# Expert-row loading with one DMA per block, filler matmuls on the TensorEngine around the router, and a later low-part split for one expert weight slab

A Trainium2 kernel in raw Bass, reviewed for correctness before it was run.

## The reference

~~~python
import math
import jax, jax.numpy as jnp
from jax import lax
import numpy as np
D_MODEL = 1024
BATCH = 1
SEQ = 512
DEPTH = 1
D_A = D_MODEL
CONV_A_WIDTH = 3
D_R = (D_MODEL * 5) // 4
N_RG_BLOCKS = 10
RG_BLOCK = D_R // N_RG_BLOCKS
CONV_R_WIDTH = 4
RG_C = 8.0
SPLITS = (D_A, 2 * D_A, 3 * D_A, 3 * D_A + D_R, 3 * D_A + 2 * D_R, 3 * D_A + 2 * D_R + D_MODEL)
D_IN = 3 * D_A + 2 * D_R + 2 * D_MODEL
N_EXPERTS = 16
N_GROUPS = 4
EXPERTS_PER_GROUP = N_EXPERTS // N_GROUPS
TOP_K = 2
D_FF_EXPERT = D_MODEL // 2
DN_ALPHA = (2.0 * DEPTH) ** 0.25
DN_BETA = (8.0 * DEPTH) ** -0.25
LN_EPS = 1e-5
kernel_name = 'hybrid_conv_rglru_grouped_moe_deepnorm'
def layer_norm(x, g, b):
    xf = x.astype(jnp.float32)
    mu = jnp.mean(xf, axis=-1, keepdims=True)
    var = jnp.mean(jnp.square(xf - mu), axis=-1, keepdims=True)
    return ((xf - mu) * lax.rsqrt(var + LN_EPS) * g.astype(jnp.float32) + b.astype(jnp.float32)).astype(x.dtype)
def causal_dwconv(u, w):
    k_width = w.shape[0]
    s = u.shape[1]
    up = jnp.pad(u, ((0, 0), (k_width - 1, 0), (0, 0)))
    y = up[:, 0:s] * w[0]
    for k in range(1, k_width):
        y = y + up[:, k:k + s] * w[k]
    return y
def linear_recurrence(a, b):
    def combine(left, right):
        a_l, b_l = left
        a_r, b_r = right
        return a_r * a_l, a_r * b_l + b_r
    _, h = lax.associative_scan(combine, (a, b), axis=1)
    return h
def block_diag(u, w, bias):
    bsz, s, _ = u.shape
    ub = u.reshape(bsz, s, N_RG_BLOCKS, RG_BLOCK)
    return (jnp.einsum('bshi,hij->bshj', ub, w) + bias).reshape(bsz, s, D_R)
def shared_group_router(xt, w_router, b_router):
    logits = xt.astype(jnp.float32) @ w_router.astype(jnp.float32) + b_router.astype(jnp.float32)
    probs = jax.nn.softmax(logits, axis=-1)
    probs_g = probs.reshape(-1, N_GROUPS, EXPERTS_PER_GROUP)
    group_score = jnp.sum(lax.top_k(probs_g, TOP_K)[0], axis=-1)
    g_sel = jnp.argmax(group_score, axis=-1)
    in_group = jnp.take_along_axis(probs_g, g_sel[:, None, None], axis=1)[:, 0]
    vals, local = lax.top_k(in_group, TOP_K)
    vals = vals / jnp.sum(vals, axis=-1, keepdims=True)
    idx = g_sel[:, None] * EXPERTS_PER_GROUP + local
    return jnp.sum(jax.nn.one_hot(idx, N_EXPERTS, dtype=jnp.float32) * vals[..., None], axis=1)
def grouped_moe(x, w_router, b_router, w_gate, w_up, w_down):
    bsz, s, d = x.shape
    xt = x.reshape(bsz * s, d)
    gates = shared_group_router(xt, w_router, b_router).astype(x.dtype)
    out = jnp.zeros_like(xt)
    for e in range(N_EXPERTS):
        h = jax.nn.silu(xt @ w_gate[e]) * (xt @ w_up[e])
        out = out + gates[:, e:e + 1] * (h @ w_down[e])
    return out.reshape(bsz, s, d)
def setup_inputs(seed: int = 0) -> dict:
    key = jax.random.key(seed)
    ks = jax.random.split(key, 24)
    def nrm(k, shape, scale):
        return jax.random.normal(k, shape, jnp.float32) * scale
    u = jax.random.uniform(ks[10], (DEPTH, D_R), jnp.float32, minval=0.9, maxval=0.999)
    p = u ** (1.0 / RG_C)
    rg_lambda = jnp.log(p) - jnp.log1p(-p)
    return {
        'x': nrm(ks[0], (BATCH, SEQ, D_MODEL), 1.0),
        'w_in': nrm(ks[1], (DEPTH, D_MODEL, D_IN), D_MODEL ** -0.5),
        'conv_a_w': nrm(ks[2], (DEPTH, CONV_A_WIDTH, D_A), CONV_A_WIDTH ** -0.5),
        'w_branch_a': nrm(ks[3], (DEPTH, D_A, D_MODEL), DN_BETA * D_A ** -0.5),
        'conv_r_w': nrm(ks[4], (DEPTH, CONV_R_WIDTH, D_R), CONV_R_WIDTH ** -0.5),
        'conv_r_b': nrm(ks[5], (DEPTH, D_R), 0.01),
        'w_rg_a': nrm(ks[6], (DEPTH, N_RG_BLOCKS, RG_BLOCK, RG_BLOCK), RG_BLOCK ** -0.5),
        'b_rg_a': nrm(ks[7], (DEPTH, N_RG_BLOCKS, RG_BLOCK), 0.01),
        'w_rg_x': nrm(ks[8], (DEPTH, N_RG_BLOCKS, RG_BLOCK, RG_BLOCK), RG_BLOCK ** -0.5),
        'b_rg_x': nrm(ks[9], (DEPTH, N_RG_BLOCKS, RG_BLOCK), 0.01),
        'rg_lambda': rg_lambda,
        'w_branch_r': nrm(ks[11], (DEPTH, D_R, D_MODEL), DN_BETA * D_R ** -0.5),
        'w_out': nrm(ks[12], (DEPTH, D_MODEL, D_MODEL), DN_BETA * D_MODEL ** -0.5),
        'ln1_g': 1.0 + nrm(ks[13], (DEPTH, D_MODEL), 0.02),
        'ln1_b': nrm(ks[14], (DEPTH, D_MODEL), 0.02),
        'w_router': nrm(ks[15], (D_MODEL, N_EXPERTS), D_MODEL ** -0.5),
        'b_router': nrm(ks[16], (N_EXPERTS,), 0.01),
        'w_exp_gate': nrm(ks[17], (DEPTH, N_EXPERTS, D_MODEL, D_FF_EXPERT), D_MODEL ** -0.5),
        'w_exp_up': nrm(ks[18], (DEPTH, N_EXPERTS, D_MODEL, D_FF_EXPERT), D_MODEL ** -0.5),
        'w_exp_down': nrm(ks[19], (DEPTH, N_EXPERTS, D_FF_EXPERT, D_MODEL), DN_BETA * D_FF_EXPERT ** -0.5),
        'ln2_g': 1.0 + nrm(ks[20], (DEPTH, D_MODEL), 0.02),
        'ln2_b': nrm(ks[21], (DEPTH, D_MODEL), 0.02),
    }
def reference(x, w_in, conv_a_w, w_branch_a, conv_r_w, conv_r_b, w_rg_a, b_rg_a, w_rg_x, b_rg_x,
              rg_lambda, w_branch_r, w_out, ln1_g, ln1_b, w_router, b_router,
              w_exp_gate, w_exp_up, w_exp_down, ln2_g, ln2_b):
    for l in range(DEPTH):
        z = x @ w_in[l]
        h_a, b_a, c_a, x_r, y_r, g_a, g_r = jnp.split(z, SPLITS, axis=-1)
        ya = (b_a * causal_dwconv(c_a * h_a, conv_a_w[l])) @ w_branch_a[l]
        xc = causal_dwconv(x_r, conv_r_w[l]) + conv_r_b[l]
        r_gate = jax.nn.sigmoid(block_diag(xc, w_rg_a[l], b_rg_a[l]))
        i_gate = jax.nn.sigmoid(block_diag(xc, w_rg_x[l], b_rg_x[l]))
        log_a = -RG_C * r_gate.astype(jnp.float32) * jax.nn.softplus(-rg_lambda[l].astype(jnp.float32))
        a_t = jnp.exp(log_a)
        b_t = jnp.sqrt(-jnp.expm1(2.0 * log_a)) * (i_gate * xc).astype(jnp.float32)
        h_r = linear_recurrence(a_t, b_t).astype(x.dtype)
        yr = (h_r * jax.nn.gelu(y_r)) @ w_branch_r[l]
        merged = jax.nn.sigmoid(g_a) * ya + jax.nn.sigmoid(g_r) * yr
        x = layer_norm(DN_ALPHA * x + merged @ w_out[l], ln1_g[l], ln1_b[l])
        moe = grouped_moe(x, w_router, b_router, w_exp_gate[l], w_exp_up[l], w_exp_down[l])
        x = layer_norm(DN_ALPHA * x + moe, ln2_g[l], ln2_b[l])
    return x
_drawn_inputs = setup_inputs
def setup_inputs(seed=0):
    import zlib
    import numpy as np
    out = dict(_drawn_inputs(seed))
    spreads = {}
    factors = {'b_rg_a': 84.043, 'b_rg_x': 32.393, 'ln2_g': 25.722, 'ln2_b': 23.947, 'conv_r_b': 2.717}
    for name, (base, spread) in spreads.items():
        noise = np.random.default_rng([zlib.crc32(name.encode()), seed]).standard_normal(out[name].shape)
        drawn = base * np.exp(spread * noise) if base else spread * noise
        out[name] = __import__('jax').numpy.asarray(drawn.astype(out[name].dtype))
    for name, factor in factors.items():
        out[name] = (out[name] * factor).astype(out[name].dtype)
    return out
~~~

## The kernel before

This version passed the check below.

Parts that the change does not touch are left out, as marked.

~~~python
from contextlib import ExitStack
import concourse.bass as bass
from concourse import mybir
P = 128
F32 = mybir.dt.float32
F32R = mybir.dt.float32r
BF16 = mybir.dt.bfloat16
I32 = mybir.dt.int32
U32 = mybir.dt.uint32
ACT = mybir.ActivationFunctionType
ALU = mybir.AluOpType
AX = mybir.AxisListType.X
ds = bass.ds
KIB = 1024
LN_EPS = 1e-5
GELU_A = 0.044715
GELU_S = 2.0 * 0.7978845608028654
class Chain:
    def __init__(self, eng, sem):
        self.eng, self.sem, self.n = eng, sem, 0
    def link(self, ins):
        ins.then_inc(self.sem, 1)
# ... lines 23 to 30 left out
def trunk_moe(nc, x, w_in, conv_a_w, w_branch_a, conv_r_w, conv_r_b, w_rg_a, b_rg_a, w_rg_x, b_rg_x,
              rg_lambda, w_branch_r, w_out, ln1_g, ln1_b, w_router, b_router,
              w_exp_gate, w_exp_up, w_exp_down, ln2_g, ln2_b, out):
    _, S, D = x.shape
    DR = conv_r_b.shape[1]
    NE, DF = w_exp_gate.shape[1], w_exp_gate.shape[3]
    GRP = 4
    NG = NE // GRP
    KD, KR, KF = D // P, DR // P, DF // P
    TT = S // P
    ALPHA = 2.0 ** 0.25
    BLOCKS = NE + (2 * S - 1) // (P + 1)
    ZEROS = 16 * (2 * BLOCKS - NE)
    assert (S, D, DR, NE, DF) == (512, 1024, 1280, 16, 512)
    COL_H, COL_B, COL_C = 0, D, 2 * D
    COL_XR, COL_YR = 3 * D, 3 * D + DR
    COL_GA, COL_GR = 3 * D + 2 * DR, 4 * D + 2 * DR
    N_XR = 0
    N_A = N_XR + KR
    N_BA = N_A + 3 * KD
    N_YR = N_BA + KD
    N_GA = N_YR + KR
    N_GR = N_GA + KD
    N_BR = N_GR + KD
    N_O = N_BR + KD
    HALVES = 2
    N_END = N_O + HALVES * KD
    SH = S // HALVES
# ... lines 59 to 64 left out
    xs = nc.dram_tensor("xs", (BLOCKS * P, D), F32, kind="Internal").ap()
    ys = nc.dram_tensor("ys", (BLOCKS * P, D), F32, kind="Internal").ap()
    with ExitStack() as ctx:
# ... lines 68 to 70 left out
        def sem(name):
            return ctx.enter_context(nc.semaphore(name))
# ... lines 73 to 105 left out
        wr = at("wr", 204, [P, KD, NE])
        decay = at("decay", 204.5, [P, 8, KR])
        brow = at("brow", 204.875, [P, NE])
        iota_e = at("iota_e", 204.9375, [P, NE])
        stat = at("stat", 206, [P, 48])
        gates = at("gates", 205.125, [P, 2, TT])
        dest = at("dest", 205.1875, [P, 2, TT], U32)
        ones_b = at("ones_b", 205.5, [P, P], BF16)
        before_b = at("before_b", 205.75, [P, P], BF16)
        slots = at("slots", 206.25, [P, P])
        alpha_i = at("alpha_i", 206.75, [P, P])
        plan = at("plan", 205.25, [P, 8], I32)
        full = at("full", 205.3125, [P, BLOCKS], I32)
        r16 = [at(f"r16_{i}", 154 + 0.25 * i, [P, TT, NE]) for i in range(20)]
        r4 = [at(f"r4_{i}", 159.5 + 0.0625 * i, [P, TT, NG]) for i in range(8)]
        r1 = [at(f"r1_{i}", 160 + 0.015625 * 2 * i, [P, TT]) for i in range(16)]
        sel = at("sel", 161, [P, TT, NE], BF16)
        r6 = at("r6", 161.25, [P, TT, NG, 6])
        onehot = at("onehot", 155.25, [P, 2, TT, NE])
        chosen = at("chosen", 155.75, [P, 2, TT, NE])
        rowsum = at("rowsum", 161.75, [P, 2, TT])
        x1T = at("x1T", 138, [P, TT, KD, P])
        ln1_gb = at("ln1_gb", 96, [P, 2, D])
        est = [at(f"est{s}", 8 * s, [P, 4, DF]) for s in range(6)]
        ehi = [at(f"ehi{s}", o, [P, 4, DF], F32R) for s, o in enumerate([48, 56, 64, 72, 108, 170])]
        elo = [at(f"elo{s}", o, [P, 4, DF], F32R) for s, o in enumerate([80, 88, 96, 116, 124, 178])]
        xe = at("xe", 138, [P, D])
        xe_hi = at("xe_hi", 142, [P, KD, P], F32R)
        xe_lo = at("xe_lo", 146, [P, KD, P], F32R)
# ... lines 135 to 143 left out
        pairs = [ctx.enter_context(nc.psum_tensor(f"ps{n}", [P, 2, S], F32)) for n in "CDAB"]
        psC = pairs[0:2]
        psA, psB = ([pair[:, i, :] for i in range(2)] for pair in pairs[2:4])
        ps6 = [psC[0][:, 0, :], psC[0][:, 1, :], psC[1][:, 0, :], psC[1][:, 1, :], psB[0], psB[1]]
        back_ps = [pairs[2], pairs[2], pairs[0], pairs[1]]
        x_landed = [sem(f"x_landed{t}") for t in range(TT)]
# ... lines 150 to 244 left out
        C_CA = lambda k, j: k * KD + j
        C_CR = lambda k, j: 3 * KD + k * KR + j
        C_CB = 3 * KD + 4 * KR
        C_BA, C_BX, C_LAM = C_CB + KR, C_CB + 2 * KR, C_CB + 3 * KR
        NROW = C_LAM + KR
        block = ctx.enter_context(nc.Block())
        def load_expert(sp, b, s, expert=None, again=False):
            if again or b > 0:
                if s < 4:
# ... lines 254 to 263 left out
            else:
                src = w.rearrange("(k p) n -> p k n", p=P)[:, :, (s - 4) * DF:(s - 3) * DF]
            sp.dma_start(est[s][:], src).then_inc(e_landed[s], 16)
        @block.sync
        def _(sp):
            for t in range(TT):
                sp.dma_start(x1[:, t, :], x2[t * P:(t + 1) * P, :]).then_inc(x_landed[t], 16)
            def load(N, p, src, K=KD):
                if not (isinstance(N, int) and N < 2):
                    sp.wait_ge(w_lo, N - 1)
                    sp.sem_inc(sp_step, 1)
                sp.dma_start(wst[p][:, 0:K, :], src).then_inc(w_landed[p], 16)
            def part(view, c0, j):
                if isinstance(j, int):
# ... lines 278 to 288 left out
            for src, n in ((conv_a_w[0].rearrange("k (j c) -> (k j) c", c=P), 3 * KD),
# ... lines 290 to 292 left out
                           (rg_lambda[0].rearrange("(j c) -> j c", c=P), KR)):
                sp.dma_start(rows[r:r + n, :], src).then_inc(rows_landed, 16)
                r += n
            load(1, 1, part(win_v, COL_XR, 1))
# ... lines 297 to 329 left out
                    load_expert(sp, 0, n // 2)
            for s in range(6):
                load_expert(sp, 1, s)
            for s in range(4):
                load_expert(sp, 2, s)
            with sp.Fori(3, NE) as b:
                for s in range(4):
                    load_expert(sp, b, s, again=True)
                for s in (4, 5):
                    load_expert(sp, b - 1, s, again=True)
            for s in (4, 5):
                load_expert(sp, NE - 1, s)
            sp.wait_ge(plan_done, 2)
            more = sp.value_load(plan[0:1, 7:8], min_val=0, max_val=BLOCKS - NE)
            with sp.If(more > 0):
                with sp.Fori(0, more) as i:
                    e = sp.value_load(plan[0:1, ds(i, 1)], min_val=0, max_val=NE - 1)
                    for s in range(6):
                        load_expert(sp, i + NE, s, expert=e, again=True)
            for n, v in enumerate((ln2_g, ln2_b)):
                sp.dma_start(ln2_gb[:, n, :], v.to_broadcast([P, D])).then_inc(ln2_landed, 16)
            for t in range(TT):
                sp.wait_ge(out_ready, t + 1)
                sp.dma_start(out2[t * P:(t + 1) * P, :], yg[:, 0, t, :]).then_inc(stored, 16)
            sp.wait_ge(stored, 16 * TT)
        @block.gpsimd
        def _(pool):
# ... lines 357 to 360 left out
            nc.gpsimd.iota(slots[:], pattern=[[1, P]], base=0, channel_multiplier=0,
                           allow_small_or_imprecise_dtypes=True).then_inc(pool_step, 1)
            pool.wait_ge(pool_step, 4)
            nc.gpsimd.affine_select(out=ident[:], in_=ones[:], compare_op=ALU.is_equal, fill=0.0,
                                    base=0, pattern=[[-1, P]], channel_multiplier=1).then_inc(masks, 1)
            nc.gpsimd.affine_select(out=before[:], in_=ones[:], compare_op=ALU.is_gt, fill=0.0,
                                    base=0, pattern=[[1, P]], channel_multiplier=-1).then_inc(masks, 1)
            pool.wait_ge(masks, 2)
            nc.gpsimd.tensor_copy(before_b[:], before[:]).then_inc(masks, 1)
            nc.gpsimd.tensor_copy(ones_b[:], ones[:]).then_inc(masks, 1)
            with pool.Fori(0, BLOCKS) as b:
                pool.wait_ge(tile_done, b + 1)
                pool.dma_start(xs[ds(b * P, P), :], zero[:]).then_inc(zero_done, 16)
            with pool.Fori(NE, BLOCKS) as b:
                pool.wait_ge(tile_done, b + (BLOCKS - NE + 1))
                pool.dma_start(ys[ds(b * P, P), :], zero[:]).then_inc(zero_done, 16)
            pool.wait_ge(zero_done, ZEROS)
            pool.wait_ge(dest_done, 1)
            for t in range(TT):
                for n in range(2):
                    pool.indirect_dma_start(
                        out=xs, out_offset=bass.IndirectOffsetOnAxis(ap=dest[:, n, t:t + 1], axis=0),
                        in_=x1[:, t, :], in_offset=None).then_inc(scat, 16)
            pool.wait_ge(scat, 16 * 2 * TT)
            PH = P // 2
            def rows_of(buf, b, r0, n):
                if isinstance(b, int):
                    return buf[b * P + r0:b * P + r0 + n, :]
                return buf[ds(b * P + r0, n), :]
            def load_rows(b, first=False):
                if not first:
                    pool.wait_ge(xe_t, b)
                    pool.wait_ge(xe_t, 2)
                pool.dma_start(xe[0:PH, :], rows_of(xs, b, 0, PH)).then_inc(xe_landed, 16)
                if first:
                    pool.dma_start(xe[PH:P, :], rows_of(xs, b, PH, PH)).then_inc(xe_landed, 16)
                else:
                    flag = pool.value_load(full[0:1, ds(b, 1)], min_val=0, max_val=1)
                    with pool.If(flag > 0):
                        pool.dma_start(xe[PH:P, :], rows_of(xs, b, PH, PH)).then_inc(xe_landed, 16)
                    with pool.If(flag < 1):
                        pool.dma_start(xe[PH:PH + 1, :], rows_of(xs, b, PH, 1)).then_inc(xe_landed, 16)
            load_rows(1, first=True)
            pool.wait_ge(plan_done, 2)
            with pool.Fori(2, NE) as b:
                load_rows(b)
            more = pool.value_load(plan[0:1, 7:8], min_val=0, max_val=BLOCKS - NE)
            with pool.If(more > 0):
                with pool.Fori(0, more) as i:
                    load_rows(i + NE)
            pool.wait_ge(all_stored, 1)
            for t in range(TT):
                for n in range(2):
                    pool.indirect_dma_start(
                        out=yg[:, n, t, :], out_offset=None, in_=ys,
                        in_offset=bass.IndirectOffsetOnAxis(ap=dest[:, n, t:t + 1], axis=0)
                    ).then_inc(got[t], 16)
        @block.tensor
        def _(pe):
# ... lines 420 to 427 left out
            pe.wait_ge(xt_lo, TT)
            pe.transpose(psB[0][:, 0:NROW], rows[0:NROW, :], ident[0:NROW, 0:NROW]).then_inc(chan_t, 1)
            def product(bank, stat, moving, K, ready=None):
                (s_hi, s_lo), (m_hi, m_lo) = stat, moving
                for k in range(K):
                    if ready is not None:
                        pe.wait_ge(ready, k + 1)
                    pe.matmul(bank, s_hi[:, k, :], m_hi[:, k, :], start=(k == 0), stop=False)
                    pe.matmul(bank, s_hi[:, k, :], m_lo[:, k, :], start=False, stop=False)
                    mm = pe.matmul(bank, s_lo[:, k, :], m_hi[:, k, :], start=False, stop=(k == K - 1))
                return mm
            def tile(N, p, bank, moving, K=KD, ready=None):
                pe.wait_ge(w_lo, N + 1)
                product(bank, (whi[p], wlo[p]), moving, K, ready).then_inc(tile_done, 1)
            def xr(j, p, first=False):
                if not first:
# ... lines 444 to 476 left out
            for N0, bank, moving, read, K in (
                    (N_BA, psA, (u_hi, u_lo), ya_done, KD),
                    (N_YR, psB, (xT_hi, xT_lo), y_sq, KD),
                    (N_GA, psA, (xT_hi, xT_lo), ga_read, KD),
                    (N_GR, psB, (xT_hi, xT_lo), gr_read, KD),
                    (N_BR, psA, (hg_hi, hg_lo), mf_done, KR)):
                if N0 == N_GA:
# ... lines 484 to 486 left out
                if N0 == N_BR:
                    pe.wait_ge(ga_read, KD)
                    pe.wait_ge(hg_l, KR)
                n = KR if N0 == N_YR else KD
                for p in range(2):
                    tile(N0 + p, p, bank[p], moving, K, ready=u_l if N0 + p == N_BA else None)
                    if N0 + p == N_BA:
                        pe.wait_ge(u_done, KD)
                with pe.Fori(1, n // 2) as i:
                    for p in range(2):
                        pe.wait_ge(read, 2 * i + (p - 1))
                        tile(2 * i + (N0 + p), p, bank[p], moving, K)
            def back(t):
                if t >= 2:
                    pe.wait_ge(res_done, t - 1)
                for k in range(KD):
                    mm = pe.transpose(psC[t % 2][:, k // 4, (k % 4) * P:(k % 4 + 1) * P],
                                      yT[:, k, t * P:(t + 1) * P], ident[:])
                mm.then_inc(y_t, 1)
            def x1_back(t):
                pe.wait_ge(x1_done, t + 1)
                if t == 1:
                    pe.wait_ge(x1T_done, 1)
                for k in range(KD):
                    mm = pe.transpose(back_ps[t][:, k // 4, (k % 4) * P:(k % 4 + 1) * P],
                                      x1[:, t, k * P:(k + 1) * P], ident[:])
                mm.then_inc(x1_t, 1)
            def router(t):
                pe.wait_ge(x1T_done, t + 1)
                for k in range(KD):
                    mm = pe.matmul(psB[0][:, t * NE:(t + 1) * NE], x1T[:, t, k, :], wr[:, k, :],
                                   start=(k == 0), stop=(k == KD - 1))
                mm.then_inc(logit_done, 1)
            pe.wait_ge(gr_read, KD)
            pe.wait_ge(small_landed, 32)
            for h in range(HALVES):
                half = [buf[:, :, h * SH:(h + 1) * SH] for buf in (mg_hi, mg_lo)]
                for j in range(KD):
                    n = h * KD + j
                    if n >= 2:
                        pe.wait_ge(yT_done, n - 1)
                    tile(N_O + n, n % 2, psB[n % 2][:, 0:SH], half, ready=mg_l if n == 0 else None)
                    if n == KD:
                        pe.wait_ge(yT_done, KD)
                        back(0)
                        back(1)
            pe.wait_ge(yT_done, HALVES * KD)
            back(2)
            back(3)
            x1_back(0)
            router(0)
            x1_back(1)
            router(1)
            x1_back(2)
            x1_back(3)
            router(2)
            router(3)
            pe.wait_ge(sel_done, 1)
            pe.wait_ge(masks, 4)
            for t in range(TT):
                for q in range(t):
                    pe.matmul(psB[1][:, t * NE:(t + 1) * NE], ones_b[:], sel[:, q, :],
                              start=(q == 0), stop=False)
                pe.matmul(psB[1][:, t * NE:(t + 1) * NE], before_b[:], sel[:, t, :], start=(t == 0), stop=True)
            for q in range(TT):
                mm = pe.matmul(psB[1][:, TT * NE:(TT + 1) * NE], ones_b[:], sel[:, q, :],
                               start=(q == 0), stop=(q == TT - 1))
            mm.then_inc(pos_done, 1)
            def rows_t(b):
                pe.wait_ge(xe_landed, b * 32)
                pe.wait_ge(xe_l, b)
                for k in range(KD):
                    mm = pe.transpose(psC[0][:, k // 4, (k % 4) * P:(k % 4 + 1) * P],
                                      xe[:, k * P:(k + 1) * P], ident[:])
                mm.then_inc(xe_t, 1)
            def gate_up(b, first=False):
                pe.wait_ge(xe_l, b + 1)
                for s in range(4):
                    if s % 2 == 0 and not first:
                        pe.wait_ge((silu_done, h_done)[s // 2], b)
                    pe.wait_ge(gu_lo, b * 4 + (s + 1))
                    for k in range(4):
                        q = 4 * (s % 2) + k
                        pe.matmul(psA[s // 2], xe_hi[:, q, :], ehi[s][:, k, :], start=(q == 0), stop=False)
                        pe.matmul(psA[s // 2], xe_hi[:, q, :], elo[s][:, k, :], start=False, stop=False)
                        mm = pe.matmul(psA[s // 2], xe_lo[:, q, :], ehi[s][:, k, :], start=False,
                                       stop=(q == KD - 1))
                    mm.then_inc(gu_used, 1)
# ... lines 575 to 581 left out
            def down(b, first=False):
                pe.wait_ge(h_l, b + 1)
                for s in range(2):
                    if not first:
                        pe.wait_ge(y_evac, b * 2 + (s - 1))
                    pe.wait_ge(d_lo, b * 2 + (s + 1))
                    for k in range(KF):
                        pe.matmul(psB[s], hT_hi[:, k, :], ehi[4 + s][:, k, :], start=(k == 0), stop=False)
                        pe.matmul(psB[s], hT_hi[:, k, :], elo[4 + s][:, k, :], start=False, stop=False)
                        mm = pe.matmul(psB[s], hT_lo[:, k, :], ehi[4 + s][:, k, :], start=False,
                                       stop=(k == KF - 1))
                    mm.then_inc(d_used, 1)
            pe.wait_ge(block0_done, 1)
            for k in range(KD):
                for t in range(TT):
                    mm = pe.matmul(psC[0][:, k // 4, (k % 4) * P:(k % 4 + 1) * P],
                                   x1[:, t, k * P:(k + 1) * P], block0[:, t, :],
                                   start=(t == 0), stop=(t == TT - 1))
            mm.then_inc(xe_t, 1)
            gate_up(0, first=True)
            rows_t(1)
            hidden_t(0, first=True)
            gate_up(1)
            rows_t(2)
            down(0, first=True)
            hidden_t(1)
            with pe.Fori(2, NE - 1) as b:
                gate_up(b)
                rows_t(b + 1)
                down(b - 1)
                hidden_t(b)
            gate_up(NE - 1)
            down(NE - 2)
            hidden_t(NE - 1)
            down(NE - 1)
            pe.wait_ge(plan_done, 2)
            more = pe.value_load(plan[0:1, 7:8], min_val=0, max_val=BLOCKS - NE)
            with pe.If(more > 0):
                with pe.Fori(0, more) as i:
                    rows_t(i + NE)
                    gate_up(i + NE)
                    hidden_t(i + NE)
                    down(i + NE)
            pe.wait_ge(diag_done, 1)
            for t in range(TT):
                if t == TT - 1:
                    pe.wait_ge(y_evac, (more + NE) * 2)
                for h in range(2):
# ... lines 630 to 638 left out
        def _(act):
            A = nc.scalar.activation
# ... lines 641 to 674 left out
            def sigmoids(j, p, first=False):
# ... lines 676 to 678 left out
                A(_tile(zbuf, j), psB[0], ACT.Sigmoid, bias=_col(chan, C_BA, j))
                A(ig[p][:], psB[1], ACT.Sigmoid, bias=_col(chan, C_BX, j)).then_inc(gate_done, 1)
            rg_round((0, 0), 0, first=True)
            rg_round((1, 0), 1, first=True)
# ... lines 683 to 697 left out
            QC = KR * S // 4
# ... lines 699 to 701 left out
            with act.Fori(0, KD // 2) as i:
                for q in range(2):
                    j, m = 2 * i + q, 3 * q
                    N = lambda n: (6 * i + (N_A + m + n), 3 * i + (N_A + m + n) // 2)
# ... lines 706 to 713 left out
                    if q == 0:
                        A(tf[:, ds(i * QC, QC)], zf[:, ds(i * QC, QC)], ACT.Tanh, scale=-0.5)
                        A(zf[:, ds(i * QC, QC)], zf[:, ds(i * QC, QC)], ACT.Exp).then_inc(a_done, 1)
                    hi(N(4), m % 2)
                    act.wait_ge(u_done, j + 1)
                    A(_tile(u_hi, j), tmp[3][:], ACT.Copy).then_inc(u_h, 1)
            act.wait_ge(zero_done, ZEROS)
            with act.Fori(0, KD // 2) as i:
                for p in range(2):
# ... lines 723 to 725 left out
                    if p == 0:
                        act.wait_ge(a_done, i + 1)
                        A(tf[:, ds(i * QC, QC)], tf[:, ds(i * QC, QC)], ACT.Sqrt).then_inc(sq_done, 1)
            act.wait_ge(bt_done, 4)
            with act.Fori(0, KR // 2) as i:
                for p in range(2):
                    j = 2 * i + p
                    act.wait_ge(tile_done, 2 * i + (N_YR + p + 1))
                    act.wait_ge(hg_done, 2 * i)
                    A(yr[p][:], psB[p], ACT.Copy).then_inc(y_sq, 1)
                    hi((2 * i + (N_YR + p + 2), i + (N_YR + p + 2) // 2), p)
                    act.wait_ge(y_q, j + 1)
# ... lines 738 to 751 left out
            def gr(i, last):
                for p in range(2):
                    act.wait_ge(tile_done, 2 * i + (N_GR + p + 1))
                    A(_tile(sgr, 2 * i + p), psB[p], ACT.Sigmoid).then_inc(gr_read, 1)
                    hi((2 * i + (N_GR + p + 2), i + (N_GR + p + 2) // 2), p, K=KR if last else KD)
            with act.Fori(0, KD // 2 - 1) as i:
# ... lines 758 to 767 left out
            def e_round(b, s, first=False):
                act.wait_ge(e_landed[s], b * 16 + 16)
                if not first:
                    if s < 4:
                        act.wait_ge(gu_used, b * 4 + (s - 3))
                    else:
                        act.wait_ge(d_used, b * 2 + (s - 5))
                A(ehi[s][:], est[s][:], ACT.Copy).then_inc(gu_hi if s < 4 else d_hi, 1)
            act.wait_ge(mg_l, KD)
            def x1_copy(t):
                act.wait_ge(x1_t, t + 1)
                A(x1T[:, t], back_ps[t][:].rearrange("p a (k c) -> p (a k) c", c=P), ACT.Copy).then_inc(x1T_done, 1)
            for n in range(HALVES * KD):
                N, h, j = N_O + n, n // KD, n % KD
                act.wait_ge(tile_done, N + 1)
                if N + 2 < N_END:
                    hi((N + 2, (N + 2) // 2), n % 2)
                A(yT[:, j, h * SH:(h + 1) * SH], psB[n % 2][:, 0:SH], ACT.Copy).then_inc(yT_done, 1)
                if n in (0, 1):
                    e_round(0, n, first=True)
# ... lines 788 to 820 left out
            def y_out(b, s, first=False):
                act.wait_ge(d_used, b * 2 + (s + 1))
                if not first:
                    act.wait_ge(y_stored, b * 16)
                A(yb[:, s * DF:(s + 1) * DF], psB[s], ACT.Copy).then_inc(y_evac, 1)
                if s == 1:
                    dst = ys[b * P:(b + 1) * P, :] if isinstance(b, int) else ys[ds(act.snap(b * P), P), :]
                    act.wait_ge(y_evac, b * 2 + 2)
                    act.dma_start(dst, yb[:]).then_inc(y_stored, 16)
# ... lines 830 to 842 left out
            turn(0, prev=False, first=True)
            turn(1, first_prev=True)
            with act.Fori(2, NE - 1) as b:
                turn(b)
            silu(NE - 1)
            e_round(NE - 1, 4)
            y_out(NE - 2, 0)
            hidden_round(NE - 1)
            e_round(NE - 1, 5)
            y_out(NE - 2, 1)
            for s in range(2):
                y_out(NE - 1, s)
            act.wait_ge(plan_done, 2)
            more = act.value_load(plan[0:1, 7:8], min_val=0, max_val=BLOCKS - NE)
            with act.If(more > 0):
                with act.Fori(0, more) as i:
                    b = i + NE
                    for s in range(4):
                        e_round(b, s)
                    rows_round(b)
                    silu(b)
                    for s in range(2):
                        e_round(b, 4 + s)
                    hidden_round(b)
                    for s in range(2):
# ... lines 868 to 873 left out
        def _(dve):
            V = nc.vector
# ... lines 876 to 887 left out
            dve.wait_ge(chan_t, 1)
            V.tensor_copy(chan[:, 0:NROW], psB[0][:, 0:NROW]).then_inc(chan_ready, 1)
            lo(1, 1)
            dve.wait_ge(decay_act, 2)
# ... lines 892 to 896 left out
            TERMS = 8
# ... lines 898 to 944 left out
            QC = KR * S // 4
# ... lines 946 to 948 left out
            def gated_conv(i):
                for q in range(2):
                    j, m = 2 * i + q, 3 * q
                    N = 6 * i + (N_A + m)
# ... lines 953 to 1016 left out
            def br(i, last):
                for p in range(2):
                    j = 2 * i + p
                    N = 2 * i + (N_BR + p)
# ... lines 1021 to 1030 left out
            lo(N_O + 1, 1)
            def e_rest(b, s):
                if s < 4:
                    dve.wait_ge(gu_hi, b * 4 + (s + 1))
                else:
                    dve.wait_ge(d_hi, b * 2 + (s - 3))
                V.tensor_tensor(elo[s][:], est[s][:], ehi[s][:], ALU.subtract).then_inc(gu_lo if s < 4 else d_lo, 1)
            def residual(t):
                dve.wait_ge(y_t, t + 1)
# ... lines 1040 to 1056 left out
            def rstd(u, n, count):
# ... lines 1058 to 1061 left out
                chain.link(V.tensor_tensor(s2, s2, s0, ALU.add))
                chain.link(V.tensor_scalar(s3, s2, 0.5, None, ALU.mult))
                chain.link(V.reciprocal(r0, s3))
            def scale_rows(row, src, u, gb, done):
                chain.link(V.scalar_tensor_tensor(row, src, stat[:, 24 + 2 * u:25 + 2 * u], gb[:, 0, :],
                                                  ALU.subtract, ALU.mult))
                V.scalar_tensor_tensor(row, row, stat[:, 38 + u:39 + u], gb[:, 1, :],
                                       ALU.mult, ALU.add).then_inc(done, 1)
            for n in range(HALVES * KD):
                if N_O + n + 2 < N_END:
                    lo(N_O + n + 2, n % 2)
                if n in (3, 4):
                    e_rest(0, n - 3)
                if n in (9, 10):
                    residual(n - 9)
# ... lines 1077 to 1082 left out
            rstd(0, 2, 1)
            for u in range(2):
                scale_rows(x1[:, u, :], x1[:, u, :], u, ln1_gb, x1_done)
            for u in range(2):
                residual(2 + u)
                dve.wait_ge(res_done, 3 + u)
                moments(_halves(x1[:, 2 + u, :], S), u)
            variance(0, 2, 8)
            rstd(0, 2, 2)
            for u in range(2):
                scale_rows(x1[:, 2 + u, :], x1[:, 2 + u, :], u, ln1_gb, x1_done)
            dve.wait_ge(x1_done, TT)
            for s in (2, 3, 4, 5):
                e_rest(0, s)
            dve.wait_ge(small_landed, 32)
            def b16(v):
                return v[:].unsqueeze(2).to_broadcast([P, TT, NE])
            def tt(o, a, b, op):
                chain.link(V.tensor_tensor(o, a, b, op))
            def red(o, a, op):
                chain.link(V.tensor_reduce(o, a, AX, op))
            k0, key = r1[3], r1[4]
            ex, iota3 = r16[1], iota_e[:].unsqueeze(1).to_broadcast([P, TT, NE])
            dve.wait_ge(logit_done, TT)
            tt(r16[0][:], psB[0][:, 0:TT * NE].rearrange("p (t e) -> p t e", e=NE),
               brow[:].unsqueeze(1).to_broadcast([P, TT, NE]), ALU.add)
            red(r1[0][:], r16[0][:], ALU.max)
# ... lines 1110 to 1149 left out
            dve.wait_ge(sel_done, 1)
            cnt, ext, inc, bb = (r16[n][:, 0, :] for n in (9, 10, 11, 12))
            pos, row = r16[13], r16[14]
            V.tensor_copy(pos[:], psB[1][:, 0:TT * NE].rearrange("p (t e) -> p t e", e=NE))
            dve.wait_ge(picked0, 1)
            V.tensor_scalar(key[:], k0[:], -1000.0, 1000.0, ALU.mult, ALU.add)
            chain.link(V.tensor_copy(cnt, psB[1][:, TT * NE:(TT + 1) * NE]))
            tt(key[:], key[:], pos[:, :, 0], ALU.add)
            for t in range(TT):
                ins = V.tensor_scalar(block0[:, t, :], slots[:], key[:, t:t + 1], None, ALU.is_equal)
            ins.then_inc(block0_done, 1)
            chain.link(V.tensor_scalar(ext, cnt, float(P), None, ALU.is_gt))
            for n in range(2, TT):
                chain.link(V.scalar_tensor_tensor(ext, cnt, float(n * P), ext, ALU.is_gt, ALU.add))
            chain.link(V.tensor_tensor_scan(inc, ones[:, 0:NE], ext, 0.0, ALU.mult, ALU.add))
            tt(bb, inc, ext, ALU.subtract)
            tt(bb, bb, iota_e[:], ALU.subtract)
            V.tensor_scalar(row[:], pos[:], float(P), None, ALU.is_ge)
            chain.link(V.tensor_scalar(bb, bb, float(P), float((NE - 1) * P), ALU.mult, ALU.add))
            tt(row[:], row[:], bb.unsqueeze(1).to_broadcast([P, TT, NE]), ALU.mult)
            tt(row[:], row[:], pos[:], ALU.add)
            chain.link(V.scalar_tensor_tensor(row[:], iota3, float(P), row[:], ALU.mult, ALU.add))
            for n in range(2):
                ins = V.tensor_tensor(chosen[:, n], onehot[:, n], row[:], ALU.mult)
            chain.link(ins)
            red(rowsum[:], chosen[:], ALU.add)
            V.tensor_copy(dest[:], rowsum[:]).then_inc(dest_done, 1)
            more_n = BLOCKS - NE
            below, owner = chosen[:].rearrange("p a t e -> p (a t) e")[:, 0:more_n], rowsum[:].rearrange("p a t -> p (a t)")[:, 0:more_n]
            dve.wait_ge(dest_done, 1)
            tt(below, inc.unsqueeze(1).to_broadcast([P, more_n, NE]),
               iota_e[:, 0:more_n].unsqueeze(2).to_broadcast([P, more_n, NE]), ALU.is_le)
            red(owner, below, ALU.add)
            chain.link(V.tensor_scalar(owner, owner, float(NE - 1), None, ALU.min))
            chain.link(V.tensor_copy(plan[:, 0:more_n], owner))
            chain.link(V.memset(full[:], 1))
            V.tensor_scalar(full[:, 0:NE], cnt, float(P // 2), None, ALU.is_gt).then_inc(plan_done, 1)
            V.tensor_copy(plan[:, 7:8], inc[:, NE - 1:NE]).then_inc(plan_done, 1)
            def rows_rest(b):
                dve.wait_ge(xe_h, b + 1)
                V.tensor_tensor(xe_lo[:], psC[0][:].rearrange("p a (k c) -> p (a k) c", c=P), xe_hi[:],
                                ALU.subtract).then_inc(xe_l, 1)
            def hidden(b, first=False):
                dve.wait_ge(silu_done, b + 1)
                dve.wait_ge(gu_used, b * 4 + 4)
                if not first:
                    dve.wait_ge(h_t, b)
                V.tensor_tensor(hb[:], sg[:], psA[1], ALU.mult).then_inc(h_done, 1)
            def hidden_rest(b):
                dve.wait_ge(h_h, b + 1)
                V.tensor_tensor(hT_lo[:], psC[1][:, 0, :].rearrange("p (k c) -> p k c", c=P), hT_hi[:],
                                ALU.subtract).then_inc(h_l, 1)
            rows_rest(0)
            def turn(b, prev=True, first=False):
                for s in range(3):
                    e_rest(b + 1, s)
                hidden(b, first)
                rows_rest(b + 1)
                e_rest(b + 1, 3)
                if prev:
                    e_rest(b, 4)
                    e_rest(b, 5)
                hidden_rest(b)
            turn(0, prev=False, first=True)
            with dve.Fori(1, NE - 1) as b:
                turn(b)
            hidden(NE - 1)
            e_rest(NE - 1, 4)
            hidden_rest(NE - 1)
            e_rest(NE - 1, 5)
            dve.wait_ge(plan_done, 2)
            more = dve.value_load(plan[0:1, 7:8], min_val=0, max_val=BLOCKS - NE)
            with dve.If(more > 0):
                with dve.Fori(0, more) as i:
                    b = i + NE
                    for s in range(4):
                        e_rest(b, s)
                    rows_rest(b)
                    hidden(b)
                    e_rest(b, 4)
                    e_rest(b, 5)
                    hidden_rest(b)
            for t in range(TT):
                for n in range(2):
                    V.tensor_scalar(diag[:, n, t, :], ident[:], gates[:, n, t:t + 1], None, ALU.mult)
            V.tensor_scalar(alpha_i[:], ident[:], ALPHA, None, ALU.mult).then_inc(diag_done, 1)
            dve.wait_ge(ln2_landed, 32)
            def summed(t):
# ... lines 1238 to 1246 left out
def _halves(row, S):
    return [row[:, h * S:(h + 1) * S] for h in range(2)]
def _std(act, count, var_done, std_done, stat, u, n):
    act.wait_ge(var_done, count + 1)
    act.activation(stat[:, 30 + u:30 + u + n], stat[:, 28 + u:28 + u + n], ACT.Sqrt).then_inc(std_done, 1)
def _tile(buf, j):
    if isinstance(j, int):
        return buf[:, j, :]
    return buf[:, ds(j, 1), :].rearrange("p a s -> p (a s)")
def _col(buf, c0, j):
    if isinstance(j, int):
        return buf[:, c0 + j:c0 + j + 1]
    return buf[:, ds(j + c0, 1)]
_INS = ["x", "w_in", "conv_a_w", "w_branch_a", "conv_r_w", "conv_r_b", "w_rg_a", "b_rg_a", "w_rg_x",
        "b_rg_x", "rg_lambda", "w_branch_r", "w_out", "ln1_g", "ln1_b", "w_router", "b_router",
        "w_exp_gate", "w_exp_up", "w_exp_down", "ln2_g", "ln2_b"]
def kernel(**inputs):
# ... lines 1264 to 1269 left out
    for name in _INS:
        a = _np.ascontiguousarray(inputs[name])
        arrays[f"in_{name}_dram"] = a
        args.append(nc.dram_tensor(f"in_{name}_dram", a.shape, _mybir.dt.from_np(a.dtype), kind="ExternalInput").ap())
    shape = inputs["x"].shape
    args.append(nc.dram_tensor("out_dram", shape, _mybir.dt.float32, kind="ExternalOutput").ap())
# ... lines 1276 to 1279 left out
~~~

## The change

The change removes the `full` table and the half-block loads, so each block's 128 rows come from `xs` in one DMA and `plan_done` needs only one increment. It adds dependency-free matmuls on an expert slab that is already resident, so the PE array stays busy and its clock stays up through the layer-norm and router waits. It also moves the subtraction that makes `elo[5]` off the path to the router and places it after the block plan is written.

~~~diff
--- before.py
+++ after.py
@@ -114,9 +114,8 @@
         before_b = at("before_b", 205.75, [P, P], BF16)
         slots = at("slots", 206.25, [P, P])
         alpha_i = at("alpha_i", 206.75, [P, P])
         plan = at("plan", 205.25, [P, 8], I32)
-        full = at("full", 205.3125, [P, BLOCKS], I32)
         r16 = [at(f"r16_{i}", 154 + 0.25 * i, [P, TT, NE]) for i in range(20)]
         r4 = [at(f"r4_{i}", 159.5 + 0.0625 * i, [P, TT, NG]) for i in range(8)]
         r1 = [at(f"r1_{i}", 160 + 0.015625 * 2 * i, [P, TT]) for i in range(16)]
         sel = at("sel", 161, [P, TT, NE], BF16)
@@ -338,9 +337,9 @@
                 for s in (4, 5):
                     load_expert(sp, b - 1, s, again=True)
             for s in (4, 5):
                 load_expert(sp, NE - 1, s)
-            sp.wait_ge(plan_done, 2)
+            sp.wait_ge(plan_done, 1)
             more = sp.value_load(plan[0:1, 7:8], min_val=0, max_val=BLOCKS - NE)
             with sp.If(more > 0):
                 with sp.Fori(0, more) as i:
                     e = sp.value_load(plan[0:1, ds(i, 1)], min_val=0, max_val=NE - 1)
@@ -381,30 +380,18 @@
                     pool.indirect_dma_start(
                         out=xs, out_offset=bass.IndirectOffsetOnAxis(ap=dest[:, n, t:t + 1], axis=0),
                         in_=x1[:, t, :], in_offset=None).then_inc(scat, 16)
             pool.wait_ge(scat, 16 * 2 * TT)
-            PH = P // 2
-            def rows_of(buf, b, r0, n):
-                if isinstance(b, int):
-                    return buf[b * P + r0:b * P + r0 + n, :]
-                return buf[ds(b * P + r0, n), :]
             def load_rows(b, first=False):
                 if not first:
                     pool.wait_ge(xe_t, b)
                     pool.wait_ge(xe_t, 2)
-                pool.dma_start(xe[0:PH, :], rows_of(xs, b, 0, PH)).then_inc(xe_landed, 16)
-                if first:
-                    pool.dma_start(xe[PH:P, :], rows_of(xs, b, PH, PH)).then_inc(xe_landed, 16)
-                else:
-                    flag = pool.value_load(full[0:1, ds(b, 1)], min_val=0, max_val=1)
-                    with pool.If(flag > 0):
-                        pool.dma_start(xe[PH:P, :], rows_of(xs, b, PH, PH)).then_inc(xe_landed, 16)
-                    with pool.If(flag < 1):
-                        pool.dma_start(xe[PH:PH + 1, :], rows_of(xs, b, PH, 1)).then_inc(xe_landed, 16)
+                src = xs[b * P:(b + 1) * P, :] if isinstance(b, int) else xs[ds(b * P, P), :]
+                pool.dma_start(xe[:], src).then_inc(xe_landed, 16)
             load_rows(1, first=True)
-            pool.wait_ge(plan_done, 2)
             with pool.Fori(2, NE) as b:
                 load_rows(b)
+            pool.wait_ge(plan_done, 1)
             more = pool.value_load(plan[0:1, 7:8], min_val=0, max_val=BLOCKS - NE)
             with pool.If(more > 0):
                 with pool.Fori(0, more) as i:
                     load_rows(i + NE)
@@ -510,8 +497,11 @@
                 for k in range(KD):
                     mm = pe.transpose(back_ps[t][:, k // 4, (k % 4) * P:(k % 4 + 1) * P],
                                       x1[:, t, k * P:(k + 1) * P], ident[:])
                 mm.then_inc(x1_t, 1)
+            def warm(n, bank=psB[1]):
+                for _ in range(n):
+                    pe.matmul(bank, ehi[0][:, 0, 0:P], ehi[0][:, 0, :], start=True, stop=True)
             def router(t):
                 pe.wait_ge(x1T_done, t + 1)
                 for k in range(KD):
                     mm = pe.matmul(psB[0][:, t * NE:(t + 1) * NE], x1T[:, t, k, :], wr[:, k, :],
@@ -532,16 +522,24 @@
                         back(1)
             pe.wait_ge(yT_done, HALVES * KD)
             back(2)
             back(3)
+            pe.wait_ge(gu_hi, 1)
             x1_back(0)
+            warm(5)
             router(0)
+            warm(3)
             x1_back(1)
+            warm(5)
             router(1)
+            warm(12)
             x1_back(2)
+            warm(3)
             x1_back(3)
             router(2)
+            warm(2)
             router(3)
+            warm(30)
             pe.wait_ge(sel_done, 1)
             pe.wait_ge(masks, 4)
             for t in range(TT):
                 for q in range(t):
@@ -552,9 +550,9 @@
                 mm = pe.matmul(psB[1][:, TT * NE:(TT + 1) * NE], ones_b[:], sel[:, q, :],
                                start=(q == 0), stop=(q == TT - 1))
             mm.then_inc(pos_done, 1)
             def rows_t(b):
-                pe.wait_ge(xe_landed, b * 32)
+                pe.wait_ge(xe_landed, b * 16)
                 pe.wait_ge(xe_l, b)
                 for k in range(KD):
                     mm = pe.transpose(psC[0][:, k // 4, (k % 4) * P:(k % 4 + 1) * P],
                                       xe[:, k * P:(k + 1) * P], ident[:])
@@ -590,8 +588,9 @@
                         pe.matmul(psB[s], hT_hi[:, k, :], elo[4 + s][:, k, :], start=False, stop=False)
                         mm = pe.matmul(psB[s], hT_lo[:, k, :], ehi[4 + s][:, k, :], start=False,
                                        stop=(k == KF - 1))
                     mm.then_inc(d_used, 1)
+            warm(8, psB[0])
             pe.wait_ge(block0_done, 1)
             for k in range(KD):
                 for t in range(TT):
                     mm = pe.matmul(psC[0][:, k // 4, (k % 4) * P:(k % 4 + 1) * P],
@@ -613,9 +612,9 @@
             gate_up(NE - 1)
             down(NE - 2)
             hidden_t(NE - 1)
             down(NE - 1)
-            pe.wait_ge(plan_done, 2)
+            pe.wait_ge(plan_done, 1)
             more = pe.value_load(plan[0:1, 7:8], min_val=0, max_val=BLOCKS - NE)
             with pe.If(more > 0):
                 with pe.Fori(0, more) as i:
                     rows_t(i + NE)
@@ -851,9 +850,9 @@
             e_round(NE - 1, 5)
             y_out(NE - 2, 1)
             for s in range(2):
                 y_out(NE - 1, s)
-            act.wait_ge(plan_done, 2)
+            act.wait_ge(plan_done, 1)
             more = act.value_load(plan[0:1, 7:8], min_val=0, max_val=BLOCKS - NE)
             with act.If(more > 0):
                 with act.Fori(0, more) as i:
                     b = i + NE
@@ -1091,9 +1090,9 @@
             rstd(0, 2, 2)
             for u in range(2):
                 scale_rows(x1[:, 2 + u, :], x1[:, 2 + u, :], u, ln1_gb, x1_done)
             dve.wait_ge(x1_done, TT)
-            for s in (2, 3, 4, 5):
+            for s in (2, 3, 4):
                 e_rest(0, s)
             dve.wait_ge(small_landed, 32)
             def b16(v):
                 return v[:].unsqueeze(2).to_broadcast([P, TT, NE])
@@ -1181,11 +1180,10 @@
                iota_e[:, 0:more_n].unsqueeze(2).to_broadcast([P, more_n, NE]), ALU.is_le)
             red(owner, below, ALU.add)
             chain.link(V.tensor_scalar(owner, owner, float(NE - 1), None, ALU.min))
             chain.link(V.tensor_copy(plan[:, 0:more_n], owner))
-            chain.link(V.memset(full[:], 1))
-            V.tensor_scalar(full[:, 0:NE], cnt, float(P // 2), None, ALU.is_gt).then_inc(plan_done, 1)
             V.tensor_copy(plan[:, 7:8], inc[:, NE - 1:NE]).then_inc(plan_done, 1)
+            e_rest(0, 5)
             def rows_rest(b):
                 dve.wait_ge(xe_h, b + 1)
                 V.tensor_tensor(xe_lo[:], psC[0][:].rearrange("p a (k c) -> p (a k) c", c=P), xe_hi[:],
                                 ALU.subtract).then_inc(xe_l, 1)
@@ -1216,9 +1214,9 @@
             hidden(NE - 1)
             e_rest(NE - 1, 4)
             hidden_rest(NE - 1)
             e_rest(NE - 1, 5)
-            dve.wait_ge(plan_done, 2)
+            dve.wait_ge(plan_done, 1)
             more = dve.value_load(plan[0:1, 7:8], min_val=0, max_val=BLOCKS - NE)
             with dve.If(more > 0):
                 with dve.Fori(0, more) as i:
                     b = i + NE
~~~

## The check

The check is the build for the chip, then a run in the instruction-level simulator with its race detector on. The run must end, and the outputs must be finite and agree with the reference within bounds. The ways it can end:

A. it passes
B. a data race: two accesses to the same memory (SBUF, PSUM or DRAM) that nothing orders, a PSUM bank conflict among them
C. a semaphore race: a wait that different increments can meet, or an increment or clear that is not ordered with a wait and can change what the wait sees
D. deadlock or hang: instructions wait on each other for ever, whether the build finds the cycle, the simulator stops, or the run times out
E. NaN or inf turns up in an output or on the way
F. wrong values: finite, but they differ from the reference by more than the check allows
G. a read of memory that was never written or still holds another tile's data, or an access out of bounds
H. the build refuses the kernel: no space, an operand or instruction that the hardware rules do not allow, or a check of the builder such as low-precision accumulation
I. the chip stops the program with an error

## The review, before the run

**Filler matmuls, operands.** `warm` reads `ehi[0][:, 0, :]` as moving and its first 128 columns as stationary, both F32R and rounded by ACT.
- The writer is `e_round(0, 0, first=True)`, the first increment of `gu_hi`. PE executes `pe.wait_ge(gu_hi, 1)` before the first `warm`. Only ACT increments `gu_hi`, and it does so in order.
- ACT has already run that round before it can bring `yT_done` to 16, which PE waits for just above. The new wait therefore cannot hang.
- The next write of `ehi[0]` is `e_round(1, 0)`, which waits for `gu_used` at 4 + (0 − 3) = 1. That increment sits on a `gate_up(0)` matmul issued after all 68 fillers.
- Nothing else may live at 48–56 KiB in this window, because `gate_up(0)` still needs the slab.
- Shapes are 128×128 against 128×512 into one 2 KiB bank, the same form as the expert matmuls.

**Filler matmuls, `psB[1]` (60 of them).** The last outside reader is ACT's `yT` copy, closed by `pe.wait_ge(yT_done, HALVES * KD)`.
- While they run, ACT copies `back_ps` (psA or psC) and DVE reads psC and the logits in `psB[0]`. `psB[0]` and `psB[1]` are the two 2 KiB halves of a pair, so they are separate banks.
- The position matmuls follow in PE order. Each group opens with `start=True`, so the filler values are overwritten. As the Trainium skill's PSUM page says, the opening matmul clears the bank's written-bits, and these groups run one after another.

**Filler matmuls, `psB[0]` (8 of them).** This place deserves the least trust, because these writes cover the logits.
- DVE reads the logits in one chained `tt(r16[0][:], psB[0]...)`, after which `sel` is computed.
- PE has already passed `pe.wait_ge(sel_done, 1)`, so that read is complete.
- DVE is reading positions and counts from `psB[1]` at this time, and the explicit `psB[0]` argument avoids that bank.
- The next user is `down(0, first=True)` on PE with `start=True`.

**Row loads.** One DMA per block gives `xe_landed` = 16·b after block b, for b from 1. `rows_t` now waits for `b * 16`.
- Block 0 still bypasses `xe`.
- `load_rows(b)` waits for `xe_t` ≥ b. The block-0 gather gives 1 and `rows_t(1)` gives 2, so `rows_t(b-1)` has finished reading `xe` before it is overwritten.
- Only one load is in flight, so partial DMA increments cannot mix between blocks.
- The full 128 rows are initialised: 23 + 7 = 30 zero DMAs make 480 = `ZEROS`, waited for before the scatters, and all eight scatters are waited for.
- `xe` shares 138–142 KiB with `x1T`. The router's reads precede `logit_done`, then `dest_done`, then the scatters, and only then the first load. Dropping Pool's early plan wait removes no ordering here.

**Plan.** `BLOCKS` = 23 and `more_n` = 7, so entries 0–6 come from the chained copy and entry 7 from the copy that increments `plan_done`.
- The chain completes entries 0–6 first, so one increment covers both.
- All five engines' waits became 1. Pool's wait still precedes its `value_load`.
- The value loads from `full` are gone together with the buffer.

**Deferred `e_rest(0, 5)`.** `d_lo` still counts slab 4 and then slab 5, and `d_hi` ≥ 2 is still waited for.
- `turn(0, prev=False)` does not repeat the slab, and `down(0)` waits for `d_lo` 2.
- The reload of `est[5]` is gated on its low part. The gating lines of `load_expert` are not shown, but the count needed for b = 1 is still 2. SP may stall longer there, yet DVE needs no later SP load between the logits and the plan, so no cycle forms.
- `ehi[5]` and `elo[5]` previously had to stay untouched until `down(0)`, so their space is free for the later write.
- ACT's rewrite of `ehi[5]` waits for `d_used` 2, which follows PE's wait on `d_lo` 2.

**Numerics.** No filler result is read. Unused rows are now zeros instead of stale finite rows. Real rows see the same arithmetic.

Chances: A 91%, B 3%, C 1%, D 2%, E 0.5%, F 1%, G 0.5%, H 0.9%, I 0.1%.

Forecast: A

## The result

The version passed the check.

## Which parts matter

Each of these was run through the same check:

- the change without its part at lines 617 to 855 (from `pe.wait_ge(plan_done, 2)`) of the kernel before: deadlocked ("DeadlockException: Deadlock detected! / simulate(): machine quiescent with 17 timeline(s) still parked — deadlock: /   core 0 I-3058: parked on SemWait { wait: SyncWait { sync_type: semaphore, id: 170, ant_name: Some("plan_done"), wait_mode: sem_ge_imm, wait_value: Some(2), wait_reg: None }, receive_overhead_ns: 12 }")

## Why

**Plan count.** The old DVE code raised `plan_done` twice, once on the `full` compare and once on the copy into `plan[:, 7:8]`. The change deletes the first. The only increment left is `V.tensor_copy(plan[:, 7:8], inc[:, NE - 1:NE]).then_inc(plan_done, 1)`, outside any loop, so the semaphore ends at 1. The waits of SP, Pool, PE, ACT and DVE were all lowered to 1 to match.

The run with a part left out decides this place. Its lines hold PE's wait, after `down(NE - 1)`, and ACT's wait, after the last `y_out(NE - 1, s)`. DVE's increment comes earlier in its own code, before `rows_rest(0)`, and nothing after it raises the count. With the old value the simulator stopped with an instruction parked on `plan_done` at `wait_value: Some(2)`. This is a missing increment, with no cycle behind it. The message does not say which engine that instruction belongs to.

One increment also covers entries 0 to 6 of the plan. They are written by `chain.link(V.tensor_copy(plan[:, 0:more_n], owner))`, ahead of the copy of entry 7. That copy is not itself a link, and the wait inside `Chain.link` is among the lines left out.

**Row loads.** Blocks 1 and up each raise `xe_landed` by 16, once, so after block b the count is 16·b, which is what `pe.wait_ge(xe_landed, b * 16)` asks for. Keeping `b * 32` would demand 32 for block 1 when only 16 can come before Pool waits for `xe_t` to reach 2, so PE would park (not run). Before Pool reuses `xe` it runs `pool.wait_ge(xe_t, b)`. The block-0 gather gives 1 and `rows_t(1)` gives 2, so `rows_t(b-1)` has finished by then. The upper rows now always come from `xs`, all of which was zeroed before the scatters, behind `pool.wait_ge(zero_done, ZEROS)`.

**Filler matmuls.** `pe.wait_ge(gu_hi, 1)` puts ACT's write of `ehi[0]` before the first `warm`. The next write of that slab waits for `gu_used` to reach 1, an increment PE issues in `gate_up(0)`, after all the fillers.

Sixty fillers write `psB[1]`. They come after `pe.wait_ge(yT_done, HALVES * KD)`, which closes ACT's last earlier read of that bank, and before the position matmuls. Those open each group with `start=True`, so no filler value survives in the 80 columns that they write and DVE reads.

The last eight go to `psB[0]`, where the logits lay. PE has by then passed `pe.wait_ge(sel_done, 1)`, and `sel` is computed from DVE's copy of the logits. Leaving out the bank argument would have sent these eight into `psB[1]` just after `pos_done`, while DVE copies positions and counts out of it. That would be a PSUM conflict (not run).

**Moved split.** `e_rest(0, 5)` still runs after `e_rest(0, 4)` and before DVE's `turn(0)`, so `d_lo` counts the slabs in the same order and reaches 2 before `down(0)` can use slab 5. Dropping it from the early loop without adding it later would leave `d_lo` one short (not run).

**What the evidence does not settle.** Only the PE and ACT plan waits have a run with the part left out. The filler banks, the `gu_hi` wait, the row counts and the moved split rest on reading the code plus the one passing run. Some lines on which they lean, such as the steps that compute `sel`, DVE's wait for `pos_done` and the reload gates in `load_expert`, are not printed. No run shows whether the fillers save time.

## On a chip

The pass does not show that the fillers keep the PE clock up. The Trainium skill's TensorE page says the activity window is free-running and that the number of cold matmuls varies from run to run, so the fixed counts (5, 3, 12, 30 and so on) would have to be measured on a chip.

## The review in hindsight

The review was right. Two steps carried it. One was matching the single remaining `plan_done` increment against the waits of all five engines, and the run that kept the old PE and ACT waits confirms that this place could hang. The other was checking both PSUM banks of the fillers separately: `yT_done` and `start=True` for `psB[1]`, `sel_done` for `psB[0]`.

It called the `psB[0]` fillers the least trusted place. No run tests that choice; the only demonstrated failure point is the plan count.

One small gap is real. It said DVE reads positions from `psB[1]` while the last eight fillers run, but did not name what keeps that read behind the position matmuls. PE increments `pos_done`; DVE's matching wait is not among the printed lines, and the review could have said so.

## What to carry to other kernels

When a change removes an increment, list every wait on that semaphore on every engine and recount it: here two waits left at 2 against one increment were enough to stop the run. Treat a matmul whose result nobody reads as a full PSUM write: find the last reader of its bank before it, the next reader after it, and the matmuls, opened with `start=True`, that overwrite the columns this reader takes. Check also that no accumulation group is open in that bank and quadrant, because the filler's own `start=True` clears its written-bits. The Trainium skill's PSUM page says two engines accessing one bank and quadrant at the same time raise an error even at disjoint columns, so the check goes by bank and quadrant.
